# Layer-norm reciprocal square roots moved to ScalarE as Ln and Exp, with activation-table preloads before the log/exp phases

A Trainium2 kernel in raw Bass, reviewed for correctness before it was run.

## The reference

~~~python
import jax
import jax.numpy as jnp
from jax import lax
import numpy as np
D_MODEL = 1024
BATCH = 1
SEQ = 256
DEPTH = 2
DEC_BATCH = 1
DEC_SEQ = 64
PAST_LEN = 512
CHUNK = 64
SUB_CHUNK = 16
N_SUB = CHUNK // SUB_CHUNK
N_EVEN = (DEPTH + 1) // 2
N_ODD = DEPTH // 2
RWKV_HEADS = 8
RWKV_HEAD_DIM = 64
RWKV_DIM = RWKV_HEADS * RWKV_HEAD_DIM
DECAY_LORA = 64
AAA_LORA = 64
GATE_LORA = 128
RWKV_PROJ = 3 * RWKV_DIM + DECAY_LORA + AAA_LORA + GATE_LORA
RWKV_SPLITS = (RWKV_DIM, 2 * RWKV_DIM, 3 * RWKV_DIM, 3 * RWKV_DIM + DECAY_LORA, 3 * RWKV_DIM + DECAY_LORA + AAA_LORA)
RWKV_GN_EPS = RWKV_HEAD_DIM * 1e-5
DECAY_SCALE = 0.6065306597126334
GLA_HEADS = 4
GLA_DK = 64
GLA_DV = 128
GLA_KDIM = GLA_HEADS * GLA_DK
GLA_VDIM = GLA_HEADS * GLA_DV
GLA_GATE_RANK = 16
GLA_TAU = 16.0
GLA_PROJ = 2 * GLA_KDIM + GLA_VDIM + GLA_GATE_RANK + GLA_VDIM
GLA_SPLITS = (GLA_KDIM, 2 * GLA_KDIM, 2 * GLA_KDIM + GLA_VDIM, 2 * GLA_KDIM + GLA_VDIM + GLA_GATE_RANK)
P_AB = RWKV_PROJ + GLA_PROJ
MIX_AB = RWKV_DIM + GLA_VDIM
HGRN_HEADS = 8
HGRN_HEAD_DIM = 128
HGRN_DIM = HGRN_HEADS * HGRN_HEAD_DIM
P_C = 4 * HGRN_DIM
D_FF = 2816
N_EXPERTS = 8
TOP_K = 2
EXPERT_D_FF = 2816
MOE_BLOCK = 128
ALPHA = (2 * DEPTH) ** 0.25
BETA = (8 * DEPTH) ** -0.25
NORM_EPS = 1e-5
kernel_name = 'hybrid_rwkv7_gla_hgrn2_moe_stream_step'
def layer_norm(x, g, b):
    x32 = x.astype(jnp.float32)
    xc = x32 - jnp.mean(x32, -1, keepdims=True)
    var = jnp.mean(xc * xc, -1, keepdims=True)
    return (xc * lax.rsqrt(var + NORM_EPS) * g + b).astype(x.dtype)
def rms_norm(x, w):
    x = x.astype(jnp.float32)
    return x * lax.rsqrt(jnp.mean(x * x, -1, keepdims=True) + NORM_EPS) * w
def swiglu(h, w1, w3, w2):
    return (jax.nn.silu(h @ w1) * (h @ w3)) @ w2
def chunk_gated_linear_attention(q, k, v, log_a, s0):
    bsz, t_len, n_h, dk = q.shape
    dv = v.shape[-1]
    n_chunks = -(-t_len // CHUNK)
    pad = n_chunks * CHUNK - t_len
    def to_chunks(a):
        a = jnp.pad(a.astype(jnp.float32), ((0, 0), (0, pad), (0, 0), (0, 0)))
        return a.reshape(bsz, n_chunks, CHUNK, n_h, a.shape[-1]).transpose(1, 0, 3, 2, 4)
    cross_mask = jnp.asarray((np.arange(CHUNK)[None, :] // SUB_CHUNK) < np.arange(N_SUB)[:, None])
    sub_causal = jnp.asarray(np.tril(np.ones((SUB_CHUNK, SUB_CHUNK), dtype=bool)))
    def body(s, blk):
        qc, kc, vc, gc = blk
        b = jnp.cumsum(gc, axis=2)
        o = jnp.einsum('bhld,bhdv->bhlv', qc * jnp.exp(b), s)
        qs = qc.reshape(bsz, n_h, N_SUB, SUB_CHUNK, dk)
        ks = kc.reshape(bsz, n_h, N_SUB, SUB_CHUNK, dk)
        vs = vc.reshape(bsz, n_h, N_SUB, SUB_CHUNK, dv)
        bs = b.reshape(bsz, n_h, N_SUB, SUB_CHUNK, dk)
        e = jnp.concatenate([jnp.zeros_like(bs[:, :, :1, 0]), bs[:, :, :-1, -1]], axis=2)
        qg = qs * jnp.exp(bs - e[:, :, :, None])
        kg = kc[:, :, None] * jnp.exp(jnp.minimum(e[:, :, :, None] - b[:, :, None], 0.0))
        sc = jnp.where(cross_mask[:, None, :], jnp.einsum('bhixd,bhisd->bhixs', qg, kg), 0.0)
        o_cross = jnp.einsum('bhixs,bhsv->bhixv', sc, vc)
        dec = jnp.where(sub_causal[:, :, None],
                        jnp.exp(jnp.minimum(bs[..., :, None, :] - bs[..., None, :, :], 0.0)), 0.0)
        sw = jnp.sum(qs[..., :, None, :] * ks[..., None, :, :] * dec, axis=-1)
        o_in = jnp.einsum('bhits,bhisv->bhitv', sw, vs)
        o = o + (o_cross + o_in).reshape(bsz, n_h, CHUNK, dv)
        b_last = b[:, :, -1]
        s = s * jnp.exp(b_last)[..., None] + jnp.einsum('bhld,bhlv->bhdv', kc * jnp.exp(b_last[:, :, None] - b), vc)
        return s, o
    s, o = lax.scan(body, s0.astype(jnp.float32), (to_chunks(q), to_chunks(k), to_chunks(v), to_chunks(log_a)))
    o = o.transpose(1, 0, 3, 2, 4).reshape(bsz, n_chunks * CHUNK, n_h, dv)[:, :t_len]
    return o, s
def rwkv7_recurrence(r, w, k, v, kk, a, s0):
    def step(s, inp):
        r_t, w_t, k_t, v_t, kk_t, a_t = inp
        sa = jnp.einsum('bhvk,bhk->bhv', s, kk_t)
        s = (s * w_t[:, :, None, :] - sa[..., None] * (kk_t * a_t)[:, :, None, :]
             + v_t[..., None] * k_t[:, :, None, :])
        return s, jnp.einsum('bhvk,bhk->bhv', s, r_t)
    seq = tuple(jnp.moveaxis(t, 1, 0) for t in (r, w, k, v, kk, a))
    s, o = lax.scan(step, s0.astype(jnp.float32), seq)
    return jnp.moveaxis(o, 0, 1), s
def mix_rwkv_gla(h, j, p, shift_prev, s_rwkv, s_gla):
    f32 = jnp.float32
    bsz, t_len, _ = h.shape
    proj = h @ p['w_in_ab'][j]
    pr, pg = proj[..., :RWKV_PROJ], proj[..., RWKV_PROJ:]
    prev = jnp.concatenate([shift_prev[:, None].astype(pr.dtype), pr[:, :-1]], axis=1)
    xs = (pr + (prev - pr) * p['rwkv_mu'][j]).astype(f32)
    r, k, v, wd, ad, gd = jnp.split(xs, list(RWKV_SPLITS), axis=-1)
    hd = (bsz, t_len, RWKV_HEADS, RWKV_HEAD_DIM)
    w = jnp.exp(-DECAY_SCALE * jax.nn.sigmoid(p['rwkv_w0'][j] + jnp.tanh(wd) @ p['rwkv_w_up'][j])).reshape(hd)
    a = jax.nn.sigmoid(p['rwkv_a0'][j] + ad @ p['rwkv_a_up'][j]).reshape(hd)
    g = jax.nn.sigmoid(gd) @ p['rwkv_g_up'][j]
    r, k, v = r.reshape(hd), k.reshape(hd), v.reshape(hd)
    kk = k * p['rwkv_k_k'][j].reshape(RWKV_HEADS, RWKV_HEAD_DIM)
    kk = kk / jnp.maximum(jnp.sqrt(jnp.sum(kk * kk, -1, keepdims=True)), 1e-12)
    k = k * (1.0 + (a - 1.0) * p['rwkv_k_a'][j].reshape(RWKV_HEADS, RWKV_HEAD_DIM))
    o, s_rwkv = rwkv7_recurrence(r, w, k, v, kk, a, s_rwkv)
    mu_o = jnp.mean(o, -1, keepdims=True)
    var_o = jnp.mean(jnp.square(o - mu_o), -1, keepdims=True)
    o = ((o - mu_o) * lax.rsqrt(var_o + RWKV_GN_EPS)).reshape(bsz, t_len, RWKV_DIM) * p['rwkv_gn_w'][j] + p['rwkv_gn_b'][j]
    bonus = jnp.sum(r * k * p['rwkv_r_k'][j], -1, keepdims=True) * v
    o_rwkv = (o + bonus.reshape(bsz, t_len, RWKV_DIM)) * g
    q, kg, vg, gz, og = jnp.split(pg.astype(f32), list(GLA_SPLITS), axis=-1)
    log_a = jax.nn.log_sigmoid(gz @ p['gla_gate_up'][j] + p['gla_gate_b'][j]) / GLA_TAU
    kd = (bsz, t_len, GLA_HEADS, GLA_DK)
    o_g, s_gla = chunk_gated_linear_attention(q.reshape(kd) * GLA_DK ** -0.5, kg.reshape(kd),
                                              vg.reshape(bsz, t_len, GLA_HEADS, GLA_DV), log_a.reshape(kd), s_gla)
    o_g = rms_norm(o_g, p['gla_norm_w'][j]).reshape(bsz, t_len, GLA_VDIM) * jax.nn.silu(og)
    out = jnp.concatenate([o_rwkv, o_g], axis=-1).astype(h.dtype) @ p['w_out_ab'][j]
    return out, pr[:, -1], s_rwkv, s_gla
def mix_hgrn2(h, j, lb, p, s0):
    f32 = jnp.float32
    bsz, t_len, _ = h.shape
    proj = (h @ p['w_in_c'][j]).astype(f32)
    q, f, i, g = jnp.split(proj, 4, axis=-1)
    lb = lb.astype(f32)
    log_f = jnp.logaddexp(jnp.log(lb), jnp.log1p(-lb) + jax.nn.log_sigmoid(f))
    k = (1.0 - lb) * jax.nn.sigmoid(-f)
    hd = (bsz, t_len, HGRN_HEADS, HGRN_HEAD_DIM)
    o, s = chunk_gated_linear_attention(jax.nn.silu(q).reshape(hd), k.reshape(hd), i.reshape(hd), log_f.reshape(hd), s0)
    o = rms_norm(o, p['hgrn_norm_w'][j]).reshape(bsz, t_len, HGRN_DIM) * jax.nn.silu(g)
    return o.astype(h.dtype) @ p['w_out_c'][j], s
def moe_swiglu(h, router, w1, w3, w2):
    f32 = jnp.float32
    bsz, t_len, d = h.shape
    x = h.reshape(-1, d)
    n_tok = x.shape[0]
    probs = jax.nn.softmax((x @ router).astype(f32), axis=-1)
    top_p, top_e = lax.top_k(probs, TOP_K)
    top_p = top_p / jnp.sum(top_p, -1, keepdims=True)
    n_slots = n_tok * TOP_K
    flat_e = top_e.reshape(-1)
    order = jnp.argsort(flat_e)
    sorted_e = flat_e[order]
    counts = jnp.bincount(flat_e, length=N_EXPERTS)
    padded = (counts + MOE_BLOCK - 1) // MOE_BLOCK * MOE_BLOCK
    group_start = jnp.cumsum(counts) - counts
    padded_end = jnp.cumsum(padded)
    padded_start = padded_end - padded
    dest = padded_start[sorted_e] + jnp.arange(n_slots) - group_start[sorted_e]
    n_blocks = -(-n_slots // MOE_BLOCK) + N_EXPERTS
    slot_token = order // TOP_K
    row_token = jnp.zeros((n_blocks * MOE_BLOCK,), jnp.int32).at[dest].set(slot_token.astype(jnp.int32))
    block_expert = jnp.minimum(jnp.searchsorted(padded_end, jnp.arange(n_blocks) * MOE_BLOCK, side='right'),
                               N_EXPERTS - 1)
    def expert_block(args):
        xb, e = args
        return (jax.nn.silu(xb @ w1[e]) * (xb @ w3[e])) @ w2[e]
    y_rows = lax.map(expert_block, (x[row_token].reshape(n_blocks, MOE_BLOCK, d), block_expert))
    y_slots = y_rows.reshape(-1, d)[dest].astype(f32) * top_p.reshape(-1)[order][:, None]
    y = jnp.zeros((n_tok, d), f32).at[slot_token].add(y_slots)
    return y.astype(h.dtype).reshape(bsz, t_len, d)
def run_trunk(x, s_rwkv, s_shift, s_gla, s_hgrn, lower_bounds, p):
    new_rwkv, new_shift, new_gla, new_hgrn = [], [], [], []
    for layer in range(DEPTH):
        j = layer // 2
        if layer % 2 == 0:
            out, sh, sr, sg = mix_rwkv_gla(x, j, p, s_shift[j], s_rwkv[j], s_gla[j])
            x = layer_norm(ALPHA * x + out, p['ln_ab_g'][j], p['ln_ab_b'][j])
            ffn = swiglu(x, p['ffn_w1'][j], p['ffn_w3'][j], p['ffn_w2'][j])
            x = layer_norm(ALPHA * x + ffn, p['ln_ffn_g'][j], p['ln_ffn_b'][j])
            new_rwkv.append(sr)
            new_shift.append(sh)
            new_gla.append(sg)
        else:
            out, sc = mix_hgrn2(x, j, lower_bounds[layer], p, s_hgrn[j])
            x = layer_norm(ALPHA * x + out, p['ln_c_g'][j], p['ln_c_b'][j])
            moe = moe_swiglu(x, p['moe_router'][j], p['moe_w1'][j], p['moe_w3'][j], p['moe_w2'][j])
            x = layer_norm(ALPHA * x + moe, p['ln_moe_g'][j], p['ln_moe_b'][j])
            new_hgrn.append(sc)
    return x, jnp.stack(new_rwkv), jnp.stack(new_shift), jnp.stack(new_gla), jnp.stack(new_hgrn)
def setup_inputs(seed: int = 0) -> dict:
    key = jax.random.key(seed)
    ks = iter(jax.random.split(key, 64))
    def nrm(shape, scale):
        return jax.random.normal(next(ks), shape, jnp.float32) * scale
    def gain(shape):
        return 1.0 + nrm(shape, 0.05)
    ne, no, ex = N_EVEN, N_ODD, N_EXPERTS
    return {
        'x_prompt': nrm((BATCH, SEQ, D_MODEL), 1.0),
        'x_sample': nrm((DEC_BATCH, DEC_SEQ, D_MODEL), 1.0),
        'state_rwkv': nrm((ne, DEC_BATCH, RWKV_HEADS, RWKV_HEAD_DIM, RWKV_HEAD_DIM), 0.3),
        'cache_rwkv_shift': nrm((ne, DEC_BATCH, RWKV_PROJ), 1.0),
        'state_gla': nrm((ne, DEC_BATCH, GLA_HEADS, GLA_DK, GLA_DV), 0.3),
        'state_hgrn': nrm((no, DEC_BATCH, HGRN_HEADS, HGRN_HEAD_DIM, HGRN_HEAD_DIM), 0.3),
        'w_in_ab': nrm((ne, D_MODEL, P_AB), D_MODEL ** -0.5),
        'rwkv_mu': jax.random.uniform(next(ks), (ne, RWKV_PROJ), jnp.float32),
        'rwkv_w0': nrm((ne, RWKV_DIM), 0.5),
        'rwkv_w_up': nrm((ne, DECAY_LORA, RWKV_DIM), 0.5 * DECAY_LORA ** -0.5),
        'rwkv_a0': nrm((ne, RWKV_DIM), 0.5),
        'rwkv_a_up': nrm((ne, AAA_LORA, RWKV_DIM), AAA_LORA ** -0.5),
        'rwkv_g_up': nrm((ne, GATE_LORA, RWKV_DIM), GATE_LORA ** -0.5),
        'rwkv_k_k': 0.85 + nrm((ne, RWKV_DIM), 0.05),
        'rwkv_k_a': gain((ne, RWKV_DIM)),
        'rwkv_r_k': nrm((ne, RWKV_HEADS, RWKV_HEAD_DIM), 0.1),
        'rwkv_gn_w': gain((ne, RWKV_DIM)),
        'rwkv_gn_b': nrm((ne, RWKV_DIM), 0.02),
        'gla_gate_up': nrm((ne, GLA_GATE_RANK, GLA_KDIM), GLA_GATE_RANK ** -0.5),
        'gla_gate_b': nrm((ne, GLA_KDIM), 0.1),
        'gla_norm_w': gain((ne, GLA_DV)),
        'w_out_ab': nrm((ne, MIX_AB, D_MODEL), BETA * MIX_AB ** -0.5),
        'ln_ab_g': gain((ne, D_MODEL)),
        'ln_ab_b': nrm((ne, D_MODEL), 0.02),
        'ffn_w1': nrm((ne, D_MODEL, D_FF), D_MODEL ** -0.5),
        'ffn_w3': nrm((ne, D_MODEL, D_FF), D_MODEL ** -0.5),
        'ffn_w2': nrm((ne, D_FF, D_MODEL), BETA * D_FF ** -0.5),
        'ln_ffn_g': gain((ne, D_MODEL)),
        'ln_ffn_b': nrm((ne, D_MODEL), 0.02),
        'w_in_c': nrm((no, D_MODEL, P_C), D_MODEL ** -0.5),
        'hgrn_lb': nrm((DEPTH, HGRN_DIM), 0.5),
        'hgrn_norm_w': gain((no, HGRN_HEAD_DIM)),
        'w_out_c': nrm((no, HGRN_DIM, D_MODEL), BETA * HGRN_DIM ** -0.5),
        'ln_c_g': gain((no, D_MODEL)),
        'ln_c_b': nrm((no, D_MODEL), 0.02),
        'moe_router': nrm((no, D_MODEL, ex), D_MODEL ** -0.5),
        'moe_w1': nrm((no, ex, D_MODEL, EXPERT_D_FF), D_MODEL ** -0.5),
        'moe_w3': nrm((no, ex, D_MODEL, EXPERT_D_FF), D_MODEL ** -0.5),
        'moe_w2': nrm((no, ex, EXPERT_D_FF, D_MODEL), BETA * EXPERT_D_FF ** -0.5),
        'ln_moe_g': gain((no, D_MODEL)),
        'ln_moe_b': nrm((no, D_MODEL), 0.02),
    }
def reference(x_prompt, x_sample, state_rwkv, cache_rwkv_shift, state_gla, state_hgrn,
              w_in_ab, rwkv_mu, rwkv_w0, rwkv_w_up, rwkv_a0, rwkv_a_up, rwkv_g_up, rwkv_k_k, rwkv_k_a,
              rwkv_r_k, rwkv_gn_w, rwkv_gn_b, gla_gate_up, gla_gate_b, gla_norm_w, w_out_ab, ln_ab_g, ln_ab_b,
              ffn_w1, ffn_w3, ffn_w2, ln_ffn_g, ln_ffn_b,
              w_in_c, hgrn_lb, hgrn_norm_w, w_out_c, ln_c_g, ln_c_b,
              moe_router, moe_w1, moe_w3, moe_w2, ln_moe_g, ln_moe_b):
    p = {
        'w_in_ab': w_in_ab, 'rwkv_mu': rwkv_mu, 'rwkv_w0': rwkv_w0, 'rwkv_w_up': rwkv_w_up,
        'rwkv_a0': rwkv_a0, 'rwkv_a_up': rwkv_a_up, 'rwkv_g_up': rwkv_g_up, 'rwkv_k_k': rwkv_k_k,
        'rwkv_k_a': rwkv_k_a, 'rwkv_r_k': rwkv_r_k, 'rwkv_gn_w': rwkv_gn_w, 'rwkv_gn_b': rwkv_gn_b,
        'gla_gate_up': gla_gate_up, 'gla_gate_b': gla_gate_b, 'gla_norm_w': gla_norm_w, 'w_out_ab': w_out_ab,
        'ln_ab_g': ln_ab_g, 'ln_ab_b': ln_ab_b, 'ffn_w1': ffn_w1, 'ffn_w3': ffn_w3, 'ffn_w2': ffn_w2,
        'ln_ffn_g': ln_ffn_g, 'ln_ffn_b': ln_ffn_b, 'w_in_c': w_in_c, 'hgrn_norm_w': hgrn_norm_w,
        'w_out_c': w_out_c, 'ln_c_g': ln_c_g, 'ln_c_b': ln_c_b, 'moe_router': moe_router,
        'moe_w1': moe_w1, 'moe_w3': moe_w3, 'moe_w2': moe_w2, 'ln_moe_g': ln_moe_g, 'ln_moe_b': ln_moe_b,
    }
    s = jax.nn.softmax(hgrn_lb.astype(jnp.float32), axis=0)
    lower_bounds = jnp.cumsum(s, axis=0) - s[0]
    nb = x_prompt.shape[0]
    f32 = jnp.float32
    y_prompt, p_rwkv, p_shift, p_gla, p_hgrn = run_trunk(
        x_prompt,
        jnp.zeros((N_EVEN, nb, RWKV_HEADS, RWKV_HEAD_DIM, RWKV_HEAD_DIM), f32),
        jnp.zeros((N_EVEN, nb, RWKV_PROJ), x_prompt.dtype),
        jnp.zeros((N_EVEN, nb, GLA_HEADS, GLA_DK, GLA_DV), f32),
        jnp.zeros((N_ODD, nb, HGRN_HEADS, HGRN_HEAD_DIM, HGRN_HEAD_DIM), f32),
        lower_bounds, p)
    y_sample, d_rwkv, d_shift, d_gla, d_hgrn = run_trunk(
        x_sample, state_rwkv, cache_rwkv_shift, state_gla, state_hgrn, lower_bounds, p)
    return (y_prompt, y_sample, p_rwkv, p_shift, p_gla, p_hgrn, d_rwkv, d_shift, d_gla, d_hgrn)
_drawn_inputs = setup_inputs
def setup_inputs(seed=0):
    import zlib
    import numpy as np
    out = dict(_drawn_inputs(seed))
    spreads = {}
    factors = {'state_rwkv': 2.688,
     'state_gla': 3.637,
     'state_hgrn': 5.059,
     'rwkv_k_k': 3.762,
     'rwkv_gn_w': 2.861,
     'rwkv_gn_b': 8.0,
     'gla_norm_w': 4.608,
     'hgrn_norm_w': 2.759}
    for name, (base, spread) in spreads.items():
        noise = np.random.default_rng([zlib.crc32(name.encode()), seed]).standard_normal(out[name].shape)
        drawn = base * np.exp(spread * noise) if base else spread * noise
        out[name] = jnp.asarray(drawn.astype(out[name].dtype))
    for name, factor in factors.items():
        out[name] = (out[name] * factor).astype(out[name].dtype)
    return out
~~~

## The kernel before

This version passed the check below.

Parts that the change does not touch are left out, as marked.

~~~python
import numpy as np
from contextlib import ExitStack
import concourse.bass as bass
from concourse import mybir
F32 = mybir.dt.float32
F32R = mybir.dt.float32r
I32 = mybir.dt.int32
U32 = mybir.dt.uint32
ALU = mybir.AluOpType
ACT = mybir.ActivationFunctionType
AX = mybir.AxisListType
P = 128
D = 1024
KC = D // P
T_PROMPT, T_SAMPLE = 256, 64
T = T_PROMPT + T_SAMPLE
C = 64
NCH = T // C
N_PROMPT_CH = T_PROMPT // C
LEVELS = 6
TILES = [(0, 128), (128, 128), (256, 64)]
RH, RN = 8, 64
RDIM = RH * RN
RF = RDIM // P
RPROJ = 3 * RDIM + 64 + 64 + 128
RPC = RPROJ // P
DECAY_SCALE = 0.6065306597126334
GN_EPS = RN * 1e-5
GH, GDK, GDV = 4, 64, 128
GK, GV, GR = GH * GDK, GH * GDV, 16
# ... lines 31 to 33 left out
P_AB = GO0 + GV
GLA_TAU = 16.0
HH, HD = 8, 128
FF = 2816
FC = FF // P
NE = 8
ALPHA = 4.0 ** 0.25
NORM_EPS = 1e-5
SC = 256
TILE = KC * SC
DENSE_RING = 4
DENSE_UNITS = 3
HALF = TILE // 2
BLK = 128
STRIPS = FF // SC
STRIP = 1024
WIDTHS = [STRIP] * (FF // STRIP) + [FF % STRIP]
NS = len(WIDTHS)
MOE_UNITS = 2 * KC * NS + FC
MOE_RING = 7
UNITS = 7
AHEAD = 4
EARLY = 5
assert MOE_UNITS % (2 * MOE_RING) == 0 and MOE_UNITS % UNITS == 0
MAX_BLOCKS = -(-T // BLK)
NX = NE * (MAX_BLOCKS - 1)
def mixed_trunk(nc, ins, outs):
    ctx = ExitStack()
    with ctx:
        def sem(name):
            return ctx.enter_context(nc.semaphore(name))
        def sb(name, shape, dt=F32):
            return ctx.enter_context(nc.sbuf_tensor(name, shape, dt))
        bank = [ctx.enter_context(nc.psum_tensor(f"bank{i}", [P, 512], F32)) for i in range(8)]
# ... lines 68 to 85 left out
        with nc.sbuf_tensor("arena", [P, arena_words], F32) as arena:
# ... lines 87 to 90 left out
        HID_PART = FC // 2
        with ExitStack() as dense:
            def dsb(name, shape, dt=F32R):
                return dense.enter_context(nc.sbuf_tensor(name, shape, dt))
# ... lines 95 to 115 left out
        x_rows = nc.dram_tensor("x_rows", (T, D), F32).ap()
        y_rows = nc.dram_tensor("y_rows", (T + BLK, D), F32).ap()
# ... lines 118 to 133 left out
        PR = pr_all.rearrange("p (f t) -> p f t", f=RPC)
        XS = tok(r.take(RPC * T), RPC)
# ... lines 136 to 138 left out
        PRC = r.take(RF * 2 * T).rearrange("p (f a t) -> p f a t", f=RF, a=2)
        QT = tok(r.take(RF * T), RF)
        KT = tok(r.take(RF * T), RF)
        GT = tok(r.take(RF * T), RF)
# ... lines 143 to 154 left out
        BV = kkT
# ... lines 156 to 167 left out
        CW = RF * RN
        m = Region(mix0, dense_top)
        TV, TQ, TK = (heads5(m.take(NCH * CW)) for _ in range(3))
# ... lines 171 to 175 left out
        H = m2.take(2 * CW).rearrange("p (g f n) -> p g f n", g=2, f=RF)
# ... lines 177 to 182 left out
        GROUPS = [[0, 1], [2, 3], [4]]
        STEPS = [[0, 4], [1], [2], [3]]
        PLACE = {c: i for i, c in enumerate([c for step in STEPS for c in step])}
        GRAMS = [("q", 0), ("q", 1), ("p", 0), ("q", 2), ("q", 3), ("p", 1), ("q", 4), ("p", 2)] + [("k", c) for c in range(NCH)]
# ... lines 187 to 206 left out
        GLA_CHUNKS = [[0, 1, 2, 3], [4]]
        STATE_OF = {1: 0, 2: 1, 3: 2, 4: 4}
# ... lines 209 to 241 left out
        stat = sb("stat", [P, 2, NCH * RF])
        mean = sb("mean", [P, T])
        lbw = sb("lbw", [P, 8, HH])
        eps_gn = sb("eps_gn", [P, 1])
        eps_norm = sb("eps_norm", [P, 1])
        lg = sb("lg", [P, 3, NE])
        rt = sb("rt", [P, 12, 3, NE])
# ... lines 249 to 258 left out
        moments = sb("moments", [P, 3, 2, 6])
        mean_var = sb("mean_var", [P, 3, 2])
        rstd = sb("rstd", [P, 3, 2])
        gate_word = sb("gate_word", [1, 1])
        cnt = sb("cnt", [P, NE])
# ... lines 264 to 306 left out
        shared["x_done"], shared["vec_done"] = ("first_copies", 0), ("first_copies", KC)
        for stage, base, count in (("y_moments", "gram_done", len(GRAMS)), ("y_var", "gram_full", len(GRAMS)), ("y_std", "h1_done", FC),
                                   ("y_scale", "tm_done", 9), ("y_normal", "tm_full", 9), ("y_scaled", "xs", RPC),
                                   ("y_done", "u_done", len(STEPS)), ("y0_done", "w1_done", len(STEPS)), ("y_in0", "x_in", 96), ("y_in1", "small_in", 96), ("y_in2", "attention_state_in", 16 * 2),
# ... lines 311 to 325 left out
        AB_COLS = [i * SC for i in range(RPROJ // SC)] + [G0, G0 + GK, G0 + 2 * GK, G0 + 2 * GK + SC, GO0, GO0 + SC]
# ... lines 327 to 343 left out
        ND = len(tiles)
        for i in range(DENSE_RING):
            shared[f"moe_in{i}"] = (f"tile_in{i}", 16 * len(range(i, ND, DENSE_RING)))
        AB_T, OUT_T = 0, len(AB_COLS)
        FFN_T = OUT_T + D // SC
        W2_T = FFN_T + 2 * STRIPS
        INC_T = W2_T + 3 * (D // SC)
        OUTC_T = INC_T + 4 * D // SC
# ... lines 352 to 364 left out
        DN = [U1[s + 1] + 2 * KC for s in range(NS - 1)] + [MOE_UNITS - WIDTHS[-1] // P]
        U1_END, U3_END = [u + KC for u in U1], [u + KC for u in U3]
        DN_END = [d + w // P for d, w in zip(DN, WIDTHS)]
# ... lines 368 to 378 left out
        IN_C_FIRST = 11
# ... lines 380 to 395 left out
        def _(pe):
# ... lines 397 to 488 left out
            def scores(a, lv):
                n_, F, NH = a["name"], a["F"], a["heads"]
                pars = NH // F
                W = P // pars
# ... lines 493 to 561 left out
            def state_chain(a, c):
# ... lines 563 to 569 left out
                TV_ = a["TVs"][:, c, :]
# ... lines 571 to 715 left out
            def layer_norm(n_):
# ... lines 717 to 721 left out
                mm.then_inc(S(n_ + "_ln_full"), 1)
                b = take((n_, "sqs"), n_ + "_std", 1)
                for k in range(KC):
                    pe.wait_ge(*at_count(n_ + "_sq", k + 1))
# ... lines 726 to 894 left out
        def _(dve):
# ... lines 896 to 922 left out
            link(dve.tensor_tensor(lbw[:, 7, :], lbw[:, 2, :], lbw[:, 6, :], ALU.add))
            link(dve.reciprocal(lbw[:, 5, :], lbw[:, 7, :]))
            link(dve.tensor_tensor(lbw[:, 5, :], lbw[:, 5, :], lbw[:, 2, :], ALU.mult))
            dve.tensor_tensor(lbw[:, 4, :], lbw[:, 0, :], lbw[:, 1, :], ALU.subtract).then_inc(S("lb_sum"), 1)
# ... lines 927 to 1046 left out
            def level(a, lv):
                n_, F, NH = a["name"], a["F"], a["heads"]
                pars = NH // F
                L = 1 << lv
# ... lines 1051 to 1176 left out
            NEARLY = NCH - 1
# ... lines 1178 to 1210 left out
                            up = dve.tensor_copy(gla_s[:, 0, f, :], d)
                        else:
                            old, new = (c - 1, c) if c < N_PROMPT_CH else (4, 5)
                            up = dve.scalar_tensor_tensor(gla_s[:, new, f, :], gla_s[:, old, f, :], ends[:, f, c:c + 1], d,
                                                          ALU.mult, ALU.add)
                    up.then_inc(S("gla_s"), 1)
                    dve.wait_ge(*at_count("gla_s", c + 1))
            gla_states([0, 1], 0)
            norm_squares(NEARLY, NCH, 1)
            gla_states([2, 3], 1)
            norm_scaled(NEARLY, NCH, 1)
            gla_states([4], 2)
            dve.wait_ge(*at_count("lora_done", 3 * RF))
            for f in range(RF):
                dve.wait_ge(*at_count("ot_full", f + 1))
                dve.scalar_tensor_tensor(oT[:, f, :], where["ot", f][:, 0:T], vcol("rwkv_gn_w", f), BV[:, f, :], ALU.mult, ALU.add)\
                   .then_inc(S("ot_done"), 1)
                dve.wait_ge(*at_count("ot_done", f + 1))
                dve.tensor_tensor(oT[:, f, :], oT[:, f, :], GT[:, f, :], ALU.mult).then_inc(S("rwkv_out"), 1)
            def layer_norm(n_, g_):
                r_, q_ = res_of(n_), sq_of(n_)
                dve.wait_ge(*at_count(n_ + "_ln_full", 1))
                for k in range(KC):
                    dve.scalar_tensor_tensor(r_[:, k, :], where[n_, "sum"][:, 0:T], -1.0 / D, r_[:, k, :], ALU.mult, ALU.add)\
                       .then_inc(S(n_ + "_centered"), 1)
                dve.wait_ge(*at_count(n_ + "_std"))
                dve.wait_ge(*at_count(n_ + "_centered", KC))
                link(dve.reciprocal(mean[:, :], mean[:, :]))
                for k in range(KC):
                    dve.scalar_tensor_tensor(r_[:, k, :], r_[:, k, :], vcol(g_, k), mean[:, :], ALU.mult, ALU.mult)\
                       .then_inc(S(n_ + "_scaled"), 1)
            def residual(full, taken, name, next_tiles):
                for j in range(KC):
                    for i in next_tiles[j]:
                        dense_rest(i)
                    dve.wait_ge(*at_count(full, j + 1))
                    dve.scalar_tensor_tensor(res[:, j, :], xT[:, j, :], ALPHA, where[name, j][:, 0:T],
                                             ALU.mult, ALU.add).then_inc(S(taken), 1)
                dve.wait_ge(*at_count(taken, KC))
            attention_end(gla)
            dense_rest(OUT_T)
            input_rest(1, oT)
            residual("out_ab_full", "ab_res", "out_ab", ahead(OUT_T + 1, 1, KC))
            layer_norm("ab", "ln_ab_g")
            input_rest(2, xT)
            for j in range(FC):
                if j % 2 == 0:
                    dense_rest(FFN_T + j + 1)
                    dense_rest(FFN_T + j + 2)
                dve.wait_ge(*at_count("h3_full", j + 1))
                dve.wait_ge(*at_count("h1_done", j + 1))
                g_ = ff_g[:, j % 2, :]
                if j >= 2:
                    dve.wait_ge(*at_count("hid_lo", j - 1))
                hi_, lo_ = hid_hi[j // HID_PART][:, j % HID_PART, :], hid_lo[j // HID_PART][:, j % HID_PART, :]
# ... lines 1266 to 1321 left out
            link(dve.tensor_reduce(t3, pr_, AX.X, ALU.add))
            link(dve.reciprocal(t4, t3))
            link(dve.tensor_tensor(pr_, pr_, rt[:, 4, :, 0:1].to_broadcast([P, 3, NE]), ALU.mult))
            pj = bc(pr_, 2, NE)
# ... lines 1326 to 1337 left out
            link(dve.tensor_scalar(t3, t3, 1e-30, None, ALU.max))
            link(dve.reciprocal(t4, t3))
            link(dve.tensor_tensor(wts[:, 0:NE, :].rearrange("p e i -> p i e"), wp, rt[:, 4, :, 0:1].to_broadcast([P, 3, NE]), ALU.mult))
            dve.tensor_scalar(rt[:, 6], sel, -1.0, 1e6, ALU.add, ALU.mult).then_inc(S("chosen"), 1)
# ... lines 1342 to 1435 left out
                        if j_extra is None:
                            choose(n + 2, e + 1, None)
                    if i + 1 == DN_END[0] + AHEAD and j_extra is None:
                        dve.wait_ge(S("e_turn"), n + 1)
                        rows_chosen(n + 2)
                    if i + 1 == U3_END[NS - 1] + AHEAD and j_extra is None:
                        features_rest(n + 2)
                    if not later and i + 1 == U3_END[1]:
                        extras()
                    if i + 1 == DN_END[NS - 2] + AHEAD:
                        hidden_rest(NS - 1)
            choose(1, 0, None)
            rows_chosen(1)
            for i in range(EARLY):
                weight_rest(0, i)
            features_rest(1)
            for j in range(6):
                residual_rows(j)
            expert_loops(dve, expert_block, lambda n: None)
            for i, (t0, n) in enumerate(TILES):
                dve.wait_ge(*at_count(f"y_in{i}", 16))
                for h in range(2):
                    dve.bn_stats(moments[0:n, i, h, :], xtok[0:n, i, h * 512:(h + 1) * 512]).then_inc(S("y_moments"), 1)
                dve.wait_ge(*at_count("y_moments", 2 * i + 2))
                dve.bn_aggr(mean_var[0:n, i, :], moments[0:n, i, :, :]).then_inc(S("y_var"), 1)
            for i, (t0, n) in enumerate(TILES):
                dve.wait_ge(*at_count("y_std", i + 1))
                link(dve.reciprocal(rstd[0:n, i, 0:1], rstd[0:n, i, 0:1]))
                dve.scalar_tensor_tensor(rstd[0:n, i, 1:2], mean_var[0:n, i, 0:1], -1.0, rstd[0:n, i, 0:1], ALU.mult, ALU.mult)\
                   .then_inc(S("y_scale"), 1)
            dve.wait_ge(*at_count("ln_gb_in", 32))
            for i, (t0, n) in enumerate(TILES):
                dve.wait_ge(*at_count("y_normal", i + 1))
                dve.tensor_tensor(xtok[0:n, i, :], xtok[0:n, i, :], ln_gb[0:n, 0, :], ALU.mult).then_inc(S("y_scaled"), 1)
                dve.wait_ge(*at_count("y_scaled", i + 1))
                dve.tensor_tensor(xtok[0:n, i, :], xtok[0:n, i, :], ln_gb[0:n, 1, :], ALU.add).then_inc(S("y_done"), 1)
        @block.scalar
        def _(act):
            chain = [0]
            def link(ins_):
                chain[0] += 1
                ins_.then_inc(S("act_chain"), 1)
                act.wait_ge(S("act_chain"), chain[0])
            def dense_rounded(i):
                act.wait_ge(*at_count(f"tile_in{i % DENSE_RING}", 16 * (i // DENSE_RING + 1)))
                for m_ in (2 * i, 2 * i + 1):
                    before = m_ - DENSE_UNITS
                    if before >= 0 and before % 2 == 0:
                        act.wait_ge(*at_count("dense_half", before // 2 + 1))
                    elif before >= 0:
                        act.wait_ge(*at_count(tiles[before // 2][2], tiles[before // 2][3]))
                    src, words = half_of(m_)
                    act.activation(wd_hi[:, m_ % DENSE_UNITS, 0:words], src, ACT.Copy).then_inc(S("dense_hi"), 1)
            def input_rounded(x, ready):
                for k in range(KC):
                    act.wait_ge(*ready(k))
                    act.activation(in_hi[:, k, :], x[:, k, :], ACT.Copy).then_inc(S("in_hi"), 1)
            dense_rounded(AB_T)
            for k in range(KC):
                act.wait_ge(*at_count("x_full", k + 1))
                act.activation(in_hi[:, k, :], where["x", k][:, 0:T], ACT.Copy).then_inc(S("in_hi"), 1)
                act.activation(xT[:, k, :], where["x", k][:, 0:T], ACT.Copy).then_inc(S("x_done"), 1)
            dense_rounded(AB_T + 1)
            for t in range(2):
                act.wait_ge(*at_count("vec_full", t + 1))
                o = 0 if t == 0 else 91
                act.activation(vec[:, o:o + at[t]], where["vec", t][:, 0:at[t]], ACT.Copy).then_inc(S("vec_done"), 1)
            act.wait_ge(*at_count("lb_in"))
            link(act.activation(lbw[:, 2, :], lbw[:, 0, :], ACT.Exp))
            act.activation(lbw[:, 6, :], lbw[:, 1, :], ACT.Exp).then_inc(S("lb_exp"), 1)
            act.wait_ge(*at_count("lb_sum", 1))
            act.activation(lbw[:, 7, :], lbw[:, 7, :], ACT.Ln).then_inc(S("lb_ln"), 1)
            act.wait_ge(*at_count("pr_zero"))
            dests = [None] * RPC + [gq[:, 0], gq[:, 1], gk[:, 0], gk[:, 1]] + [gv[:, i] for i in range(4)] + \
                    [gog[:, i] for i in range(4)]
            def projected(i):
                for j in (2 * i, 2 * i + 1):
                    act.wait_ge(*at_count("ab_full", j + 1))
                    b = where["ab", j]
                    if dests[j] is None:
                        act.activation(PR[:, j, 1:T_PROMPT + 1], b[:, 0:T_PROMPT], ACT.Copy)
                        act.activation(PR[:, j, T_PROMPT + 2:T + 2], b[:, T_PROMPT:T], ACT.Copy).then_inc(S("ab_done"), 1)
                    else:
                        fn = ACT.Silu if j >= RPC + 8 else ACT.Copy
                        act.activation(dests[j], b[:, 0:T], fn, scale=GDK ** -0.5 if j < RPC + 2 else 1.0)\
                           .then_inc(S("ab_done"), 1)
            for i in range(RPC // 2 + 1):
                if i:
                    dense_rounded(AB_T + i + 1)
                projected(i)
            act.wait_ge(*at_count("xs", RPC))
            act.wait_ge(*at_count("last_copied", 2))
            act.activation(XS[0:64, 12, :], XS[0:64, 12, :], ACT.Tanh).then_inc(S("lora_in"), 1)
            act.activation(XS[:, 13, :], XS[:, 13, :], ACT.Sigmoid).then_inc(S("lora_in"), 1)
            for n in range(3 * RF):
                act.wait_ge(*at_count("lora_full", n + 1))
                f, b = n % RF, where["lora", n][:, 0:T]
                if n < RF:
                    ins_ = act.activation(lw[:, f, :], b, ACT.Sigmoid, bias=vcol("rwkv_w0", f))
                elif n < 2 * RF:
                    ins_ = act.activation(aT[:, f, :], b, ACT.Sigmoid, bias=vcol("rwkv_a0", f))
                else:
                    ins_ = act.activation(GT[:, f, :], b, ACT.Copy)
                ins_.then_inc(S("lora_done"), 1)
            dense_rounded(AB_T + 9)
            act.wait_ge(*at_count("decay_sums"))
            act.activation(s2, s1, ACT.Exp).then_inc(S("decay_exp"), 1)
            act.wait_ge(*at_count("decay_exp", 1))
            act.activation(s1, bT, ACT.Exp).then_inc(S("decay_exp"), 1)
            act.activation(lw, bT, ACT.Exp, scale=-1.0).then_inc(S("decay_exp"), 1)
            projected(8)
            dense_rounded(AB_T + 10)
            act.wait_ge(*at_count("kk_norm", RF))
            link(act.activation(QT, QT, ACT.Ln))
            act.activation(QT, QT, ACT.Exp, scale=-0.5).then_inc(S("decay_exp"), 1)
            for g in range(2):
                act.wait_ge(*at_count("last_full", g + 1))
                act.activation(lrow[:, g, :], where["last", g][0:RPC, 0:P], ACT.Copy).then_inc(S("last_rows"), 1)
            projected(9)
            dense_rounded(AB_T + 11)
            projected(10)
            dense_rounded(AB_T + 12)
            projected(11)
            projected(12)
            act.wait_ge(*at_count("ab_full", len(dests) + 1))
            act.activation(gz_s[:, :], where["ab", len(dests)][0:GR, 0:T], ACT.Copy).then_inc(S("ab_done"), 1)
            for f in range(2):
                act.wait_ge(*at_count("gate_full", f + 1))
                act.activation(gla_b[:, f, :], where["gate", f][:, 0:T], ACT.Identity, bias=vcol("gla_gate_b", f))\
                   .then_inc(S("gate_done"), 1)
            def in_c(i):
                for j in (2 * i, 2 * i + 1):
                    act.wait_ge(*at_count("in_c_full", j + 1))
                    dst = (hf, hq, hi, hg)[j // KC][:, j % KC, :]
                    act.activation(dst, where["in_c", j][:, 0:T], ACT.Silu if j // KC in (1, 3) else ACT.Copy)\
                       .then_inc(S("in_c_done"), 1)
            def softplus_neg_abs(a, x, tile=None):
                link(act.activation(a["E"], x, ACT.Abs))
                if tile is not None:
                    dense_rounded(INC_T + tile + 1)
                link(act.activation(a["E"], a["E"], ACT.Exp, scale=-1.0))
                if tile is not None:
                    in_c(tile)
                act.activation(a["E"], a["E"], ACT.Ln, bias=1.0).then_inc(S(a["name"] + "_softplus"), 1)
            def level(a, lv):
                n_ = a["name"]
                L = 1 << lv
                hl = L // 2
                eb = a["E"].rearrange("p f t -> p (f t)").rearrange("p (n l) -> p n l", l=L)
                act.wait_ge(*at_count(n_ + "_dist", lv))
                act.activation(eb[:, :, hl:L], eb[:, :, hl:L], ACT.Exp)
                act.activation(eb[:, :, 0:hl], eb[:, :, 0:hl], ACT.Exp, scale=-1.0).then_inc(S(n_ + "_e"), 1)
            def chain_operands(a):
                n_ = a["name"]
                act.wait_ge(*at_count(n_ + "_dist", LEVELS + 1))
                act.activation(a["E"], a["b"], ACT.Exp).then_inc(S(n_ + "_e"), 1)
                act.activation(a["KD"], a["KD"], ACT.Exp, scale=-1.0).then_inc(S(n_ + "_e"), 1)
            def state_chain(a, c):
                n_, F, NH = a["name"], a["F"], a["heads"]
# ... lines 1595 to 1622 left out
            def attention_end(a):
# ... lines 1624 to 1629 left out
                for hh in range(NH):
                    act.wait_ge(*at_count(n_ + "_rms_full", hh + 1))
                    link(act.activation(a["sq"][:, hh, :], where[n_, "rms", hh][:, 0:T], ACT.Ln,
                                        bias=eps_norm[:, :], scale=1.0 / a["vdim"]))
                    act.activation(a["sq"][:, hh, :], a["sq"][:, hh, :], ACT.Exp, scale=-0.5).then_inc(S(n_ + "_rms"), 1)
            act.activation(Tt.rearrange("p c f n -> p (c f) n"), bc(ident2[:, :], 1, NCH * RF), ACT.Copy).then_inc(S("unit_blocks"), 1)
            act.wait_ge(*at_count("rwkv_ready"))
# ... lines 1637 to 1651 left out
            def norm_std(a0_, a1_, i):
                cols = slice(RF * a0_, RF * a1_)
                act.wait_ge(*at_count("gn_sums", i + 1))
                link(act.activation(stat[:, 1, cols], stat[:, 1, cols], ACT.Ln, bias=eps_gn[:, :], scale=1.0 / RN))
                act.activation(stat[:, 1, cols], stat[:, 1, cols], ACT.Exp, scale=-0.5).then_inc(S("gn_std"), 1)
            NEARLY = NCH - 1
            for i, step in enumerate(STEPS):
                n = len(step)
                place = PLACE[step[0]]
                if i == len(STEPS) - 1:
                    norm_squares(0, NEARLY, 0)
                act.wait_ge(*at_count("seq_full", 4 * i + 2))
                act.activation(U[:, place:place + n].rearrange("p c f n -> p (c f n)"), where["u", i][:, 0:n * CW], ACT.Copy)\
                   .then_inc(S("u_done"), 1)
                if i < len(STEPS) - 2:
                    level(gla, LEVELS - 1 + i)
                elif i == len(STEPS) - 2:
                    chain_operands(gla)
                act.wait_ge(*at_count("seq_full", 4 * i + 4))
                act.activation(Osb[:, place:place + n].rearrange("p c f n -> p (c f n)"), where["o", i][:, 0:n * CW], ACT.Copy)\
                   .then_inc(S("o_done"), 1)
            norm_std(0, NEARLY, 0)
            gla_rows(3, 5)
            norm_squares(NEARLY, NCH, 1)
            norm_std(NEARLY, NCH, 1)
            gla_outputs()
            act.wait_ge(*at_count("hout_full", 1))
            act.activation(Hout.rearrange("p g f n -> p (g f n)"), where["hout", 0][:, :], ACT.Copy).then_inc(S("hout_done"), 1)
            def layer_norm(n_, stage=None):
                for k in range(KC):
                    act.wait_ge(*at_count(n_ + "_centered", k + 1))
                    act.activation(sq_of(n_)[:, k, :], res_of(n_)[:, k, :], ACT.Square).then_inc(S(n_ + "_sq"), 1)
                act.wait_ge(*at_count(n_ + "_ln_full", 2))
                act.activation(mean[:, :], where[n_, "sqs"][:, 0:T], ACT.Sqrt, bias=eps_norm[:, :], scale=1.0 / D)\
                   .then_inc(S(n_ + "_std"), 1)
                for k in range(KC):
                    act.wait_ge(*at_count(n_ + "_scaled", k + 1))
                    r_ = res_of(n_)[:, k, :]
                    act.activation(xT[:, k, :], r_, ACT.Identity, bias=vcol(f"ln_{n_}_b", k)).then_inc(S(n_ + "_ln"), 1)
                    if stage is not None:
                        act.activation(in_hi[:, k, :], r_, ACT.Identity, bias=vcol(f"ln_{n_}_b", k)).then_inc(S("in_hi"), 1)
            attention_end(gla)
            dense_rounded(OUT_T)
            input_rounded(oT, lambda k: at_count("rwkv_out", k + 1) if k < RF else at_count("gla_out", k - RF + 1))
            for i in range(OUT_T + 1, FFN_T + 1):
                dense_rounded(i)
            layer_norm("ab", 2)
            for j in range(FC):
                dense_rounded(FFN_T + j + 1)
                if j % 2 == 0:
                    for jj in (j, j + 1):
                        act.wait_ge(*at_count("h1_full", jj + 1))
                        if jj >= 4:
                            act.wait_ge(*at_count("ffn_g", jj - 3))
                        act.activation(ff_s[:, jj % 4, :], where["h1", jj][:, 0:T], ACT.Silu).then_inc(S("h1_done"), 1)
            for i in range(W2_T + 1, INC_T + 1):
                dense_rounded(i)
            layer_norm("ffn", 3)
            for i in range(4):
                dense_rounded(INC_T + i + 1)
                in_c(i)
            act.wait_ge(*at_count("in_c_done", 8))
            softplus_neg_abs(hgrn, hf, 4)
            act.wait_ge(*at_count("hgrn_min"))
            act.activation(hf, hf, ACT.Sigmoid, scale=-1.0).then_inc(S("hgrn_sig"), 1)
            dense_rounded(INC_T + 6)
            in_c(5)
            act.wait_ge(*at_count("hgrn_gap"))
            softplus_neg_abs(hgrn, hgrn["Z"], 6)
            for i in range(7, 10):
                dense_rounded(INC_T + i + 1)
                in_c(i)
            dense_rounded(INC_T + 11)
            def rest_of_in_c(lv):
                if IN_C_FIRST + lv - 2 < 4 * KC // 2:
                    in_c(IN_C_FIRST + lv - 2)
                if IN_C_FIRST + lv <= 4 * KC // 2:
                    dense_rounded(INC_T + IN_C_FIRST + lv)
                if lv == LEVELS:
                    for i in range(2 * NCH):
                        act.wait_ge(*at_count("hgrn_tm_full", i + 1))
                        act.activation(hgrn["TVs"][0:C, i // 2, (i % 2) * 512:(i % 2 + 1) * 512],
                                       where["hgrn", "tm", i][0:C, :], ACT.Copy).then_inc(S("hgrn_tm"), 1)
            for lv in range(1, LEVELS + 1):
                level(hgrn, lv)
                rest_of_in_c(lv)
            chain_operands(hgrn)
            for c in range(NCH):
                state_chain(hgrn, c)
            attention_end(hgrn)
            input_rounded(hq, lambda k: at_count("hgrn_out", k + 1))
            for i in range(OUTC_T + 1, ND):
                dense_rounded(i)
            layer_norm("c")
            for j in range(6):
                act.wait_ge(*at_count("xtok_full", j + 1))
                n = TILES[j // 2][1]
                act.activation(xtok[0:n, j // 2, (j % 2) * 512:(j % 2 + 1) * 512], where["xtok", j][0:n, :], ACT.Copy)\
                   .then_inc(S("xtok_done"), 1)
                if j % 2 == 1:
                    act.wait_ge(*at_count("xtok_done", j + 1))
                    act.dma_start(x_rows[TILES[j // 2][0]:TILES[j // 2][0] + n, :], xtok[0:n, j // 2, :]).then_inc(S("x_rows_in"), 16)
            act.wait_ge(*at_count("logits_shifted"))
            act.activation(rt[:, 1], lg[:, :, :], ACT.Exp).then_inc(S("router_exp"), 1)
            def weight_rounded(n, i):
                p = i // 2
                act.wait_ge(*at_count(f"moe_in{p % MOE_RING}", 16 * (n * (MOE_UNITS // 2 // MOE_RING) + p // MOE_RING + 1)))
                if i >= UNITS or not isinstance(n, int):
                    act.wait_ge(S("e_used"), n * MOE_UNITS + i - UNITS + 1)
                act.activation(w_hi[:, i % UNITS, 0:unit_words(i)], moe_unit(i), ACT.Copy).then_inc(S("e_hi"), 1)
            def features_rounded(count):
                for half in range(2):
                    act.wait_ge(S("e_features_full"), 2 * count - 1 + half)
                    act.activation(xe_hi[:, 4 * half:4 * half + 4, :], E_T[half][:, :].rearrange("p (k n) -> p k n", k=4),
                                   ACT.Copy).then_inc(S("e_rows_hi"), 1)
            def outputs(n):
                act.wait_ge(S("e_used"), n * MOE_UNITS)
                act.wait_ge(S("e_turn"), n)
                for half in range(2):
                    act.activation(ey[:, half * 512:(half + 1) * 512], E_Y[half][:, :], ACT.Copy, scale=slot_w[:, 0:1])\
                       .then_inc(S("e_y"), 1)
            def expert_block(n, e, j_extra):
# ... lines 1774 to 1781 left out
                    dst = gt_hi if s < NS - 1 else gz_hi
                    for h, (c0, c1) in enumerate(parts(s)):
                        act.wait_ge(S("e_gt_full"), 2 * (n * NS + s) + h + 1)
                        act.activation(dst[:, c0:c1], E_T[h][:, 0:c1 - c0], ACT.Copy).then_inc(S("e_gt_hi"), 1)
                if j_extra is not None:
                    outputs(n)
                    features_rounded(n + 2)
                for i in range(0 if later else EARLY, MOE_UNITS):
                    weight_rounded(n, i)
                    if later and j_extra is None and i + 1 == AHEAD:
                        outputs(n)
                    for s in range(NS):
                        if i + 1 == U1_END[s] + AHEAD:
                            silu(s)
                            if s:
                                hidden_rounded(s - 1)
                    if j_extra is None and i + 1 == U3_END[NS - 1] + AHEAD:
                        act.wait_ge(S("e_used"), n * MOE_UNITS + U3_END[NS - 1])
                        features_rounded(n + 2)
                    if i + 1 == DN_END[NS - 2] + AHEAD:
                        hidden_rounded(NS - 1)
            for i in range(EARLY):
                weight_rounded(0, i)
            features_rounded(1)
            act.wait_ge(*at_count("x_rows_in", 48))
            act.wait_ge(*at_count("y0_done", 6))
            expert_loops(act, expert_block, outputs)
            for i, (t0, n) in enumerate(TILES):
                act.wait_ge(*at_count("y_var", i + 1))
                act.activation(rstd[0:n, i, 0:1], mean_var[0:n, i, 1:2], ACT.Sqrt, bias=eps_norm[0:n, :]).then_inc(S("y_std"), 1)
            for i, (t0, n) in enumerate(TILES):
                act.wait_ge(*at_count("y_scale", i + 1))
                act.activation(xtok[0:n, i, :], xtok[0:n, i, :], ACT.Identity, scale=rstd[0:n, i, 0:1], bias=rstd[0:n, i, 1:2])\
                   .then_inc(S("y_normal"), 1)
        @block.gpsimd
        def _(pool):
            chain = [0]
            def link(ins_):
                chain[0] += 1
                ins_.then_inc(S("pool_chain"), 1)
                pool.wait_ge(S("pool_chain"), chain[0])
            def keep(m, pattern, base, mult, op=ALU.is_ge):
                link(pool.affine_select(out=m, in_=m, compare_op=op, fill=0.0, base=base, pattern=pattern,
                                        channel_multiplier=mult))
            link(pool.memset(ident[:, :], 1.0))
            pool.affine_select(out=ident[:, :], in_=ident[:, :], compare_op=ALU.is_equal, fill=0.0, base=0,
                               pattern=[[-1, P]], channel_multiplier=1).then_inc(S("masks"), 1)
            link(pool.memset(wup[:, :], 0.0))
            pool.memset(aup[:, :], 0.0).then_inc(S("lora_zero"), 1)
            pool.memset(PR[:, :, 0:1], 0.0).then_inc(S("pr_zero"), 1)
            for m_ in (ones, utri):
                link(pool.memset(m_[:, :], 1.0))
            keep(utri[:, :], [[1, P]], -1, -1)
            link(pool.memset(bdones[:, :], 0.0))
            for par in range(2):
                rows = slice(64 * par, 64 * par + 64)
                link(pool.memset(bdones[rows, rows], 1.0))
# ... lines 1839 to 1849 left out
            link(pool.memset(eps_gn[:, :], GN_EPS))
            link(pool.memset(eps_norm[:, :], NORM_EPS))
            link(pool.iota(slots[:, :], [[1, BLK]], base=0, channel_multiplier=0, allow_small_or_imprecise_dtypes=True))
            link(pool.iota(cand[:, 2, :].rearrange("p (r e) -> p r e", e=NE), [[0, MAX_BLOCKS - 1], [1, NE]], base=0,
# ... lines 1854 to 1860 left out
            link(pool.memset(gate_word[:, :], 0.0))
            pool.memset(mean[:, :], 1.0).then_inc(S("masks"), 1)
            link(pool.memset(lower[:, :, :], 1.0))
            link(pool.memset(upper[:, :, :], 1.0))
# ... lines 1865 to 1999 left out
_OUTS = [(1, T_PROMPT, D), (1, T_SAMPLE, D)] + \
        2 * [(1, 1, RH, RN, RN), (1, 1, RPROJ), (1, 1, GH, GDK, GDV), (1, 1, HH, HD, HD)]
def kernel(**inputs):
# ... lines 2003 to 2008 left out
    for name, value in inputs.items():
        a = _np.ascontiguousarray(value)
        arrays[f"in_{name}"] = a
        ins[name] = nc.dram_tensor(f"in_{name}", a.shape, _mybir.dt.from_np(a.dtype), kind="ExternalInput").ap()
    for i, shape in enumerate(_OUTS):
        outs.append(nc.dram_tensor(f"out_{i}", shape, _mybir.dt.float32, kind="ExternalOutput").ap())
# ... lines 2015 to 2018 left out
~~~

## The change

The three feature-major layer norms and the final token-major norm took a square root on ScalarE and a reciprocal on VectorE. Both now compute `exp(-0.5 * ln(var + eps))` on ScalarE, so VectorE loses one linked instruction per feature-major norm and one per tile in the final norm, and `Sqrt` leaves the kernel. Ln and Exp share one table set, so the norms need no switch to a sqrt set. `logs_and_exps()` requests that set ahead of waits, so that its load is hidden.

~~~diff
--- before.py
+++ after.py
@@ -1234,9 +1234,8 @@
                     dve.scalar_tensor_tensor(r_[:, k, :], where[n_, "sum"][:, 0:T], -1.0 / D, r_[:, k, :], ALU.mult, ALU.add)\
                        .then_inc(S(n_ + "_centered"), 1)
                 dve.wait_ge(*at_count(n_ + "_std"))
                 dve.wait_ge(*at_count(n_ + "_centered", KC))
-                link(dve.reciprocal(mean[:, :], mean[:, :]))
                 for k in range(KC):
                     dve.scalar_tensor_tensor(r_[:, k, :], r_[:, k, :], vcol(g_, k), mean[:, :], ALU.mult, ALU.mult)\
                        .then_inc(S(n_ + "_scaled"), 1)
             def residual(full, taken, name, next_tiles):
@@ -1459,9 +1458,8 @@
                 dve.wait_ge(*at_count("y_moments", 2 * i + 2))
                 dve.bn_aggr(mean_var[0:n, i, :], moments[0:n, i, :, :]).then_inc(S("y_var"), 1)
             for i, (t0, n) in enumerate(TILES):
                 dve.wait_ge(*at_count("y_std", i + 1))
-                link(dve.reciprocal(rstd[0:n, i, 0:1], rstd[0:n, i, 0:1]))
                 dve.scalar_tensor_tensor(rstd[0:n, i, 1:2], mean_var[0:n, i, 0:1], -1.0, rstd[0:n, i, 0:1], ALU.mult, ALU.mult)\
                    .then_inc(S("y_scale"), 1)
             dve.wait_ge(*at_count("ln_gb_in", 32))
             for i, (t0, n) in enumerate(TILES):
@@ -1475,8 +1473,10 @@
             def link(ins_):
                 chain[0] += 1
                 ins_.then_inc(S("act_chain"), 1)
                 act.wait_ge(S("act_chain"), chain[0])
+            def logs_and_exps():
+                act.preload_act_table_set("natural_log_exp_and_others")
             def dense_rounded(i):
                 act.wait_ge(*at_count(f"tile_in{i % DENSE_RING}", 16 * (i // DENSE_RING + 1)))
                 for m_ in (2 * i, 2 * i + 1):
                     before = m_ - DENSE_UNITS
@@ -1499,8 +1499,9 @@
             for t in range(2):
                 act.wait_ge(*at_count("vec_full", t + 1))
                 o = 0 if t == 0 else 91
                 act.activation(vec[:, o:o + at[t]], where["vec", t][:, 0:at[t]], ACT.Copy).then_inc(S("vec_done"), 1)
+            logs_and_exps()
             act.wait_ge(*at_count("lb_in"))
             link(act.activation(lbw[:, 2, :], lbw[:, 0, :], ACT.Exp))
             act.activation(lbw[:, 6, :], lbw[:, 1, :], ACT.Exp).then_inc(S("lb_exp"), 1)
             act.wait_ge(*at_count("lb_sum", 1))
@@ -1536,8 +1537,9 @@
                     ins_ = act.activation(aT[:, f, :], b, ACT.Sigmoid, bias=vcol("rwkv_a0", f))
                 else:
                     ins_ = act.activation(GT[:, f, :], b, ACT.Copy)
                 ins_.then_inc(S("lora_done"), 1)
+            logs_and_exps()
             dense_rounded(AB_T + 9)
             act.wait_ge(*at_count("decay_sums"))
             act.activation(s2, s1, ACT.Exp).then_inc(S("decay_exp"), 1)
             act.wait_ge(*at_count("decay_exp", 1))
@@ -1556,8 +1558,9 @@
             projected(10)
             dense_rounded(AB_T + 12)
             projected(11)
             projected(12)
+            logs_and_exps()
             act.wait_ge(*at_count("ab_full", len(dests) + 1))
             act.activation(gz_s[:, :], where["ab", len(dests)][0:GR, 0:T], ACT.Copy).then_inc(S("ab_done"), 1)
             for f in range(2):
                 act.wait_ge(*at_count("gate_full", f + 1))
@@ -1681,10 +1684,10 @@
                 for k in range(KC):
                     act.wait_ge(*at_count(n_ + "_centered", k + 1))
                     act.activation(sq_of(n_)[:, k, :], res_of(n_)[:, k, :], ACT.Square).then_inc(S(n_ + "_sq"), 1)
                 act.wait_ge(*at_count(n_ + "_ln_full", 2))
-                act.activation(mean[:, :], where[n_, "sqs"][:, 0:T], ACT.Sqrt, bias=eps_norm[:, :], scale=1.0 / D)\
-                   .then_inc(S(n_ + "_std"), 1)
+                link(act.activation(mean[:, :], where[n_, "sqs"][:, 0:T], ACT.Ln, bias=eps_norm[:, :], scale=1.0 / D))
+                act.activation(mean[:, :], mean[:, :], ACT.Exp, scale=-0.5).then_inc(S(n_ + "_std"), 1)
                 for k in range(KC):
                     act.wait_ge(*at_count(n_ + "_scaled", k + 1))
                     r_ = res_of(n_)[:, k, :]
                     act.activation(xT[:, k, :], r_, ACT.Identity, bias=vcol(f"ln_{n_}_b", k)).then_inc(S(n_ + "_ln"), 1)
@@ -1703,8 +1706,9 @@
                         act.wait_ge(*at_count("h1_full", jj + 1))
                         if jj >= 4:
                             act.wait_ge(*at_count("ffn_g", jj - 3))
                         act.activation(ff_s[:, jj % 4, :], where["h1", jj][:, 0:T], ACT.Silu).then_inc(S("h1_done"), 1)
+            logs_and_exps()
             for i in range(W2_T + 1, INC_T + 1):
                 dense_rounded(i)
             layer_norm("ffn", 3)
             for i in range(4):
@@ -1715,8 +1719,9 @@
             act.wait_ge(*at_count("hgrn_min"))
             act.activation(hf, hf, ACT.Sigmoid, scale=-1.0).then_inc(S("hgrn_sig"), 1)
             dense_rounded(INC_T + 6)
             in_c(5)
+            logs_and_exps()
             act.wait_ge(*at_count("hgrn_gap"))
             softplus_neg_abs(hgrn, hgrn["Z"], 6)
             for i in range(7, 10):
                 dense_rounded(INC_T + i + 1)
@@ -1734,8 +1739,9 @@
                                        where["hgrn", "tm", i][0:C, :], ACT.Copy).then_inc(S("hgrn_tm"), 1)
             for lv in range(1, LEVELS + 1):
                 level(hgrn, lv)
                 rest_of_in_c(lv)
+            logs_and_exps()
             chain_operands(hgrn)
             for c in range(NCH):
                 state_chain(hgrn, c)
             attention_end(hgrn)
@@ -1805,11 +1811,13 @@
             features_rounded(1)
             act.wait_ge(*at_count("x_rows_in", 48))
             act.wait_ge(*at_count("y0_done", 6))
             expert_loops(act, expert_block, outputs)
+            logs_and_exps()
             for i, (t0, n) in enumerate(TILES):
                 act.wait_ge(*at_count("y_var", i + 1))
-                act.activation(rstd[0:n, i, 0:1], mean_var[0:n, i, 1:2], ACT.Sqrt, bias=eps_norm[0:n, :]).then_inc(S("y_std"), 1)
+                link(act.activation(rstd[0:n, i, 0:1], mean_var[0:n, i, 1:2], ACT.Ln, bias=eps_norm[0:n, :]))
+                act.activation(rstd[0:n, i, 0:1], rstd[0:n, i, 0:1], ACT.Exp, scale=-0.5).then_inc(S("y_std"), 1)
             for i, (t0, n) in enumerate(TILES):
                 act.wait_ge(*at_count("y_scale", i + 1))
                 act.activation(xtok[0:n, i, :], xtok[0:n, i, :], ACT.Identity, scale=rstd[0:n, i, 0:1], bias=rstd[0:n, i, 1:2])\
                    .then_inc(S("y_normal"), 1)
~~~

## The check

The check is the build for the chip, then a run in the instruction-level simulator with its race detector on. The run must end, and the outputs must be finite and agree with the reference within bounds. The ways it can end:

A. it passes
B. a data race: two accesses to the same memory (SBUF, PSUM or DRAM) that nothing orders, a PSUM bank conflict among them
C. a semaphore race: a wait that different increments can meet, or an increment or clear that is not ordered with a wait and can change what the wait sees
D. deadlock or hang: instructions wait on each other for ever, whether the build finds the cycle, the simulator stops, or the run times out
E. NaN or inf turns up in an output or on the way
F. wrong values: finite, but they differ from the reference by more than the check allows
G. a read of memory that was never written or still holds another tile's data, or an access out of bounds
H. the build refuses the kernel: no space, an operand or instruction that the hardware rules do not allow, or a check of the builder such as low-precision accumulation
I. the chip stops the program with an error

## The review, before the run

**`mean`, feature-major norms (ab, ffn, c).** ScalarE now writes `mean` twice. `link(act.activation(mean[:, :], ..., ACT.Ln, ...))` waits on `act_chain` before the in-place Exp reads it, so the same-engine read after write is ordered. Only the Exp increments `n_ + "_std"`, and it does so once, as the Sqrt did. VectorE still has `dve.wait_ge(*at_count(n_ + "_std"))` before the `scalar_tensor_tensor` loop reads `mean`. The deleted `link(dve.reciprocal(...))` ordered only its own write, which is gone. The following wait on `_centered` for KC still covers `r_`.

**Reuse of `mean` by the next norm.** ScalarE waits `n_ + "_scaled"` for k + 1 = 1..8 before it leaves `layer_norm`. Every VectorE read of `mean` is therefore complete before the next Ln overwrites it. The gpsimd memset of `mean` precedes the Ln exactly as it preceded the Sqrt.

**PSUM bank of `sqs`.** PE takes it with `take((n_, "sqs"), n_ + "_std", 1)`, so `_std` releases it. The Ln reads the bank and has finished before the Exp issues, so release at the Exp is later than needed and safe. No second engine gains access to the bank.

**`rstd` in the tail.** ScalarE waits `y_var`, runs a linked Ln, then an Exp that increments `y_std` once per tile. VectorE waits `y_std` at i + 1 and multiplies by `rstd[0:n, i, 0:1]`. ScalarE later reads both columns after `y_scale`. That path, ScalarE to VectorE and back, orders its own Exp write before the read. `y_std` sits on `h1_done` at base FC; the increments remain FC, then 3, so the base holds.

**Chain semaphores.** ScalarE gains 3 + 3 = 6 links and VectorE loses 6. Each `link` counts in Python and waits at once. The three tail links come after `expert_loops`, whose bodies can run a data-dependent number of times. A link inside such a body would break the count. The visible ScalarE expert code (`weight_rounded`, `features_rounded`, `outputs`) uses only `e_` and `moe_in` semaphores with counts built from `n`, and no link. The hidden lines for `silu` and `hidden_rounded` are few, and a static link there would already be wrong on a second trip.

**Deadlock.** VectorE issues all three `bn_aggr` before it waits on `y_std`. ScalarE waits only on `y_var` and on its own chain in that loop. No cycle appears.

**Numerics.** The scale is right: `scale=1.0 / D` and bias eps go into the Ln, and -0.5 into the Exp. This gives (var + eps)^-0.5, and both VectorE users now expect the reciprocal. The argument is at least 1e-5, so Ln stays finite. Only rows `0:n` are touched in the tail. The kernel already uses the same pair in `norm_std` and `attention_end`. The Trainium skill ("ScalarE: Activation LUTs") measures exp at up to 165 ULP, about 1e-5 to 2e-5 relative. In a norm this is mostly a common scale per token, so a changed expert choice needs a nearly exact tie.

**Table preloads.** `natural_log_exp_and_others` is a set that the same skill page lists with both functions. Silu, Sigmoid and Tanh still run between preloads, for instance `in_c(4)` between Exp and Ln inside `softplus_neg_abs`. The back end must keep inserting loads there, which that page says it does before every activation that needs one. The preload touches no tensor named by the kernel and no semaphore. Removing Sqrt does not increase pressure on the eight sets per NEFF.

**Least trust.** `act.preload_act_table_set(...)` is new to the visible code. Its existence, its acceptance after runtime loops and its coexistence with automatic loads rest on the builder. The tail links after `expert_loops` come second.

Chances: A 80%, B 3%, C 2%, D 3%, E 1%, F 4%, G 1%, H 5%, I 1%.

Forecast: A.

## The result

The version passed the check. It also gave the right result on a Trainium2 chip.

## Which parts matter

Each of these was run through the same check:

- the change without its part at lines 1238 to 1238 (from `link(dve.reciprocal(mean[:, :], mean[:, :]))`) of the kernel before: gave wrong values ("output 0 (1, 256, 1024): relative error 1.365e+00 (under 2e-2 is asked for); farthest at (0, 228, 489): 3.2883493900299072 for -3.495671272277832 / output 1 (1, 64, 1024): relative error 1.362e+00 (under 2e-2 is asked for); farthest at (0, 18, 325): -1.4871259927749634 for 4.82038688659668 / output 2 (1, 1, 8, 64, 64): relative error 6.592e-06 (under 2e-2 is asked for); farthest at (0, 0, 7, 7, 61): -1.6161428689956665 for -1.6161835193634033")
- the change without its part at lines 1560 to 1686 (from `act.wait_ge(*at_count("ab_full", len(dests) + 1))`) of the kernel before: gave wrong values ("output 0 (1, 256, 1024): relative error 1.365e+00 (under 2e-2 is asked for); farthest at (0, 228, 489): 3.288349151611328 for -3.495671272277832 / output 1 (1, 64, 1024): relative error 1.362e+00 (under 2e-2 is asked for); farthest at (0, 18, 325): -1.4871267080307007 for 4.82038688659668 / output 2 (1, 1, 8, 64, 64): relative error 6.592e-06 (under 2e-2 is asked for); farthest at (0, 0, 7, 7, 61): -1.6161428689956665 for -1.6161835193634033")
- the change without its part at lines 1738 to 1811 (from `chain_operands(hgrn)`) of the kernel before: gave wrong values ("output 0 (1, 256, 1024): relative error 1.053e+00 (under 2e-2 is asked for); farthest at (0, 34, 561): -10.977521896362305 for -5.346449375152588 / output 1 (1, 64, 1024): relative error 1.051e+00 (under 2e-2 is asked for); farthest at (0, 18, 325): 10.091251373291016 for 4.82038688659668 / output 2 (1, 1, 8, 64, 64): relative error 6.592e-06 (under 2e-2 is asked for); farthest at (0, 0, 7, 7, 61): -1.6161428689956665 for -1.6161835193634033")

## Why

The change holds because each norm moves the reciprocal across engines as one consistent pair. ScalarE now delivers `exp(-0.5 * ln(var + eps))`, and VectorE no longer inverts it. The runs with a part left out decide this.

**Feature-major norms.** With `link(dve.reciprocal(mean[:, :], mean[:, :]))` left in, VectorE inverts an already inverted value, so `r_` is multiplied by the standard deviation. Output 0 is then off by 1.365e+00.

With the ScalarE side left out instead, the old `ACT.Sqrt` hands VectorE the standard deviation directly. The error is again 1.365e+00, and the farthest point is the same, (0, 228, 489): 3.2883493900299072 against 3.288349151611328. Two routes to the same wrong factor agree to about seven digits there. That part also held one `logs_and_exps()` call, but the agreement points to the norm arithmetic.

**Tail norm.** With its ScalarE side left out, `rstd[0:n, i, 0:1]` holds the square root. That part also held two `logs_and_exps()` calls. At (0, 18, 325) the result is 10.091251373291016 for 4.82038688659668, a ratio of about 2.09. Multiplying by the standard deviation instead of dividing scales the normalised value by the variance. A variance near 2 fits this ratio and the relative error of about 1.05; that is inference.

Output 2, the RWKV state, stays at 6.592e-06 in all three runs, since it is formed before the first norm.

**Order on `mean`.** The Ln is wrapped in `link`, so `act.wait_ge(S("act_chain"), chain[0])` stands between it and the in-place Exp. Only the Exp carries `.then_inc(S(n_ + "_std"), 1)`, so VectorE's `dve.wait_ge(*at_count(n_ + "_std"))` cannot be met by the half-finished value. Putting that increment on the Ln would release VectorE too early; without the link, the Exp's read would have nothing ordering it after the Ln's write. Both slips: not run. Before the next norm, ScalarE has waited on all eight `_scaled` increments, so no VectorE read of `mean` is outstanding.

**Order on `rstd`.** Per tile there is one linked Ln and one Exp that increments `y_std`, three increments in all, as before. VectorE reads after `y_std`; ScalarE's final `ACT.Identity` reads after `y_scale`, which follows that VectorE instruction.

**PSUM.** In the printed code the Ln is the only reader of `where[n_, "sqs"]`. `take((n_, "sqs"), n_ + "_std", 1)` releases the bank at the Exp, after the Ln is complete.

**Chain counts.** ScalarE gains six links and VectorE loses six. The tail links come after `expert_loops`; the passing run shows that the `act_chain` count is still in step there for the inputs that were run.

The evidence does not settle whether any preload is needed or hides its load (each alone: not run), nor what the tail's VectorE reciprocal would do if it alone were kept (not run). No time is shown.

## On a chip

The version also gave the right result on a Trainium2 chip, so correctness of the Ln/Exp pair and of the tables in force is not left open for that run. A simulator pass alone would leave the table contents in doubt: the Trainium skill, under "ScalarE: Activation LUTs", states that a function missing from the active set gives wrong numbers without a fault. Nothing shown says whether the preloads save time on the chip.

## The review in hindsight

The forecast was right. The deciding step was that the expression "gives (var + eps)^-0.5, and both VectorE users now expect the reciprocal"; the feature-major runs break that pairing from either side and the tail run breaks it from the ScalarE side, and all three fail on values. The trace of `mean` through the link, `_std` and `_scaled` was also the right one to make.

The review placed the least trust in `act.preload_act_table_set(...)`. That was fair, since the builder call was new to the visible code, but it turned out to be accepted, after the runtime loops too.

Its concern about links after `expert_loops` was closed partly by reasoning about lines not printed; the pass agrees with it for the inputs that were run. No real flaw stands out.

## What to carry to other kernels

When a function such as a reciprocal moves from one engine to another, check that every consumer changed with its producer: here, in the feature-major norms, either half alone ran to the end and gave finite, wrong outputs. When one instruction becomes two in place on the same engine, off TensorE (here ScalarE), check that a completion wait or an explicit drain stands between them and that only the second carries the increment the other engine waits on. Outputs that are formed before the changed point and stay correct help to locate such a fault.
